# A change to a kernel

A Trainium2 kernel in raw Bass. Each change is traced through the code before it is run; then its result is given, and at the end why.

## The inputs

From the reference program:

~~~python
D_MODEL = 1024
BATCH = 1
SEQ = 256
DEPTH = 2
GRID_W = 64
CTX_LEN = 256
MIX_WIDTH = D_MODEL
N_BRANCH = 3
EPS = 1e-6
ROPE_THETA = 10000.0
SSD_HEAD_DIM = 64
SSD_HEADS = MIX_WIDTH // SSD_HEAD_DIM
SSD_GROUPS = 4
SSD_HPG = SSD_HEADS // SSD_GROUPS
SSD_STATE = 128
SSD_CONV = 5
SSD_CHUNK = 128
SSD_CONV_DIM = MIX_WIDTH + 2 * SSD_GROUPS * SSD_STATE
SSD_PROJ = MIX_WIDTH + SSD_CONV_DIM + 2 * SSD_HEADS
RWKV_HEAD_DIM = 64
RWKV_HEADS = MIX_WIDTH // RWKV_HEAD_DIM
RWKV_DECAY_LORA = 64
RWKV_AAA_LORA = 64
RWKV_GATE_LORA = 128
RWKV_GN_EPS = 64e-5
RWKV_PROJ = 3 * MIX_WIDTH + RWKV_DECAY_LORA + RWKV_AAA_LORA + RWKV_GATE_LORA
RWKV_SPLITS = [MIX_WIDTH, 2 * MIX_WIDTH, 3 * MIX_WIDTH, 3 * MIX_WIDTH + RWKV_DECAY_LORA, 3 * MIX_WIDTH + RWKV_DECAY_LORA + RWKV_AAA_LORA]
NA_HEAD_DIM = 64
NA_HEADS = MIX_WIDTH // NA_HEAD_DIM
NA_ROWS = 8
NA_COLS = 16
NA_QBLK = 16
NA_PROJ = 3 * MIX_WIDTH
GATE_PROJ = N_BRANCH * D_MODEL
MOE_GROUPS = 4
MOE_EXPERTS_PER_GROUP = 4
~~~

The reference program's inputs, by name, type and shape:

~~~text
x: float32 [1, 256, 1024]
c: float32 [1, 1024]
ctx: float32 [1, 256, 1024]
c_ctx: float32 [1024]
w_mod: float32 [2, 1024, 6144]
b_mod: float32 [2, 6144]
norm1_w: float32 [2, 1024]
norm2_w: float32 [2, 1024]
w_in: float32 [2, 1024, 12576]
ssd_conv_w: float32 [2, 5, 2048]
ssd_conv_b: float32 [2, 2048]
ssd_dt_bias: float32 [2, 2, 16]
ssd_a_log: float32 [2, 2, 16]
ssd_d: float32 [2, 16]
ssd_norm_w: float32 [2, 1024]
rwkv_mu: float32 [2, 3328]
rwkv_w0: float32 [2, 2, 1024]
rwkv_w2: float32 [2, 2, 64, 1024]
rwkv_a0: float32 [2, 2, 1024]
rwkv_a2: float32 [2, 2, 64, 1024]
rwkv_g2: float32 [2, 128, 1024]
rwkv_k_k: float32 [2, 1024]
rwkv_k_a: float32 [2, 1024]
rwkv_r_k: float32 [2, 16, 64]
rwkv_ln_w: float32 [2, 1024]
rwkv_ln_b: float32 [2, 1024]
na_rpb: float32 [2, 16, 15, 31]
w_branch: float32 [2, 3, 1024, 1024]
w_out: float32 [2, 1024, 1024]
moe_w_group: float32 [2, 1024, 4]
moe_b_group: float32 [2, 4]
moe_w_expert: float32 [2, 1024, 16]
moe_b_expert: float32 [2, 16]
moe_w_gate: float32 [2, 16, 1024, 768]
moe_w_up: float32 [2, 16, 1024, 768]
moe_w_down: float32 [2, 16, 768, 1024]
final_norm_w: float32 [1024]
~~~

## The kernel

This version passes the check below. Parts that the changes do not touch are left out, as marked.

~~~python
from collections import namedtuple
from contextlib import ExitStack, contextmanager
import numpy as np
import concourse.bass as bass
from concourse import mybir
F32 = mybir.dt.float32
ALU = mybir.AluOpType
ACT = mybir.ActivationFunctionType
AX = mybir.AxisListType
P = 128
D = 1024
KT = D // P
LC = 256
TT = 512
NT = TT // P
# ... lines 16 to 76 left out
    before = (j[:, None] < j[None]).astype(np.float32)
# ... lines 78 to 90 left out
    put("namask", np.tile(np.where(ok, 0.0, NEG), (2, 4)))
# ... lines 92 to 95 left out
    def __init__(self, eng, sem, turn=0, per=0, before=0):
        self.eng, self.sem, self.base, self.per, self.n = eng, sem, turn * per if per else 0, per, before
        self.before = before
# ... lines 99 to 110 left out
def phase(nc, names):
    _phase[0] += 1
    with ExitStack() as st:
        sems = namedtuple("Semaphores", names)(*(st.enter_context(nc.semaphore(f"{n}_{_phase[0]}")) for n in names.split()))
        yield sems
        for s in sems:
            nc.sync.sem_clear(s)
        nc.all_engine_barrier()
def const(k, name):
    at, n = CONSTS[name]
    return k.const[:, at:at + n]
def col(k, name, j=0, n=1):
    at, _ = COLS[name]
# ... lines 124 to 153 left out
        for dst, src in slab_parts(k, k.plans[0], h):
# ... lines 155 to 165 left out
    ask_next_slabs(k, sp, [(free[h], turns) for h in range(2)])
# ... lines 167 to 179 left out
def modulation(k):
    nc, l = k.nc, k.layer
    with ExitStack() as st:
        s = st.enter_context(phase(nc, "loaded0 loaded1 slab_free0 slab_free1 rows_done row_free turned silu_c vec"))
        sc = st.enter_context(nc.sbuf_tensor(f"silu_c{l}", [P, KT, 2], F32))
        rows = st.enter_context(nc.sbuf_tensor(f"mod_rows{l}", [2, 12, 512], F32))
        block = st.enter_context(nc.Block())
# ... lines 187 to 189 left out
        def _(sp):
            load_slabs(k, sp, s, k.d.w_mod[l], 0, TURNS)
        @block.scalar
        def _(act):
            nc.scalar.activation(sc[:], k.cvec[:], ACT.Silu).then_inc(s.silu_c, 1)
            act.sem_inc(s.row_free, 2)
            with act.Fori(0, TURNS) as it:
                for h in range(2):
                    act.wait_ge(s.rows_done, it * 2 + (h + 1))
                    nc.scalar.activation(rows[:, bass.ds(it * 2 + h, 1)], k.bank[1 + h][0:2].rearrange("p (o c) -> p o c", o=1), ACT.Copy)\
                        .then_inc(s.row_free, 1)
# ... lines 201 to 214 left out
                mm = nc.tensor.transpose(pm[:, j], rows[:, j // 4, P * (j % 4):P * (j % 4) + P], const(k, "ident")[0:2, 0:2])
# ... lines 216 to 227 left out
def norm(k, src, dst, t0, mode):
    nc, l = k.nc, k.layer
    n = TT - t0
    with ExitStack() as st:
# ... lines 232 to 236 left out
        block = st.enter_context(nc.Block())
        @block.scalar
        def _(act):
# ... lines 240 to 248 left out
            for m in range(KT):
                act.wait_ge(s.scaled, m + 1)
                for c in range(t0 // LC, 2):
                    nc.scalar.activation(dst[:, m, LC * c:LC * c + LC], xr[:, m % 2, LC * c:LC * c + LC], ACT.Identity,
                                         bias=k.mod[:, shift + m, c:c + 1],
                                         scale=k.nscale[:, mode, m, c:c + 1]).then_inc(s.moved, 1)
        @block.tensor
        def _(pe):
            for m in range(KT):
                pe.wait_ge(s.square, m + 1)
                nc.tensor.matmul(k.bank[0][:, 0:n], const(k, "ones"), sq[:, m % 2, t0:],
                                 start=m == 0, stop=m == KT - 1).then_inc(s.square_used, 1)
# ... lines 261 to 276 left out
def project(k, w, col0, tiles, dst, t0=0):
# ... lines 278 to 280 left out
        block = st.enter_context(nc.Block())
# ... lines 282 to 284 left out
        def _(sp):
            load_slabs(k, sp, s, w, col0, turns)
        @block.tensor
        def _(pe):
            multiply_slabs(pe, nc, s, k.ring, k.h[:, :, t0:], banks, turns)
        @block.scalar
        def _(act):
            act.sem_inc(s.bank_free, 4)
            with act.Fori(0, turns) as it:
                for j in range(8):
                    act.wait_ge(s.tile_done, it * 8 + (j + 1))
                    nc.scalar.activation(dst[:, bass.ds(it * 8 + j, 1), t0:], three(banks[j % 4], 1), ACT.Copy)\
                        .then_inc(s.bank_free, 1)
def merge(k, b, src, t0):
# ... lines 299 to 301 left out
    with ExitStack() as st:
        s = st.enter_context(phase(nc, "loaded0 loaded1 slab_free gate_done proj_done gate_free sig_done added"))
        sg = st.enter_context(nc.sbuf_tensor(f"sg{l}{b}", [P, 2, TT], F32))
        block = st.enter_context(nc.Block())
# ... lines 306 to 309 left out
        def _(sp):
            take_first_slabs(k, sp, (s.loaded0, s.loaded1), 32)
            for it in range(1, turns):
                for h in range(2):
                    sp.wait_ge(s.slab_free, 2 * it + h - 1)
                    loaded, at = (s.loaded0, s.loaded1)[h], 512 * it + 256 * h
                    sp.dma_start(slab(h)[:, 0], wg[:, :, C_GATE + D * b + at:C_GATE + D * b + at + 256]).then_inc(loaded, 16)
                    sp.dma_start(slab(h)[:, 1], wb[:, :, at:at + 256]).then_inc(loaded, 16)
            ask_next_slabs(k, sp, [(s.slab_free, 2 * turns - 1), (s.slab_free, 2 * turns)])
# ... lines 319 to 337 left out
        def _(act):
            act.sem_inc(s.gate_free, 2)
            with act.Fori(0, turns) as it:
                for t in range(4):
                    act.wait_ge(s.gate_done, it * 4 + (t + 1))
                    act.wait_ge(s.gate_free, it * 4 + (t + 1))
                    nc.scalar.activation(sg[:, t % 2, t0:], k.bank[t % 2][:, 0:n], ACT.Sigmoid).then_inc(s.sig_done, 1)
        @block.vector
        def _(v):
            with v.Fori(0, turns) as it:
                for t in range(4):
                    v.wait_ge(s.sig_done, it * 4 + (t + 1))
                    v.wait_ge(s.proj_done, it * 4 + (t + 1))
                    dst = k.acc[:, bass.ds(it * 4 + t, 1), t0:]
# ... lines 352 to 362 left out
        block = st.enter_context(nc.Block())
        banks = [b[:, t0:] for b in k.bank[0:4]]
        @block.sync
        def _(sp):
            load_slabs(k, sp, s, k.d.w_out[l], 0, 1)
        @block.tensor
        def _(pe):
            multiply_slabs(pe, nc, s, k.ring, k.acc[:, :, t0:], banks, 1)
        @block.vector
        def _(v):
            add_gated(nc, v, s, k, banks, 16, t0)
def add_gated(nc, v, s, k, banks, at, t0):
    v.sem_inc(s.bank_free, 4)
    for m in range(KT):
        v.wait_ge(s.tile_done, m + 1)
        for c in range(t0 // LC, 2):
            ins = nc.vector.scalar_tensor_tensor(k.x[:, m, LC * c:LC * c + LC], banks[m % 4][:, LC * c - t0:LC * c - t0 + LC],
                                                 k.mod[:, at + m, c:c + 1], k.x[:, m, LC * c:LC * c + LC], ALU.mult, ALU.add)
        ins.then_inc(s.bank_free, 1)
def conv_project(k, xbc):
    nc, l = k.nc, k.layer
    with ExitStack() as st:
        s = st.enter_context(phase(nc, STREAM + " padded taps conv_done taps_free"))
        raw = st.enter_context(nc.sbuf_tensor(f"raw{l}", [P, 2, 2, LC + 4], F32))
        cv = st.enter_context(nc.sbuf_tensor(f"conv{l}", [P, 2, 2, LC], F32))
        block = st.enter_context(nc.Block())
        banks = k.bank[0:4]
        @block.sync
        def _(sp):
            load_slabs(k, sp, s, k.d.w_in[l], C_XBC, 2)
        @block.tensor
        def _(pe):
            multiply_slabs(pe, nc, s, k.ring, k.h, banks, 2)
        def finish(act, it, j):
            act.wait_ge(s.conv_done, it * 8 + (j + 1))
            nc.scalar.activation(xbc[:, bass.ds(it * 8 + j, 1), :], cv[:, j % 2].rearrange("p a b -> p (a b)").rearrange("p (o c) -> p o c", o=1),
                                 ACT.Silu).then_inc(s.taps_free, 1)
        @block.scalar
        def _(act):
            act.sem_inc(s.bank_free, 4)
            act.wait_ge(s.taps, 1)
            with act.Fori(0, 2) as it:
                for j in range(8):
                    act.wait_ge(s.tile_done, it * 8 + (j + 1))
                    act.wait_ge(s.taps_free, it * 8 + (j + 1))
                    nc.scalar.activation(raw[:, j % 2, :, 2:2 + LC], three(banks[j % 4][:], 2), ACT.Copy).then_inc(s.padded, 1)
# ... lines 409 to 414 left out
        def _(v):
# ... lines 416 to 418 left out
            with v.Fori(0, 2) as it:
                do = Steps(v, s.taps, it, 40, 1)
                for j in range(8):
# ... lines 422 to 424 left out
                    for i in range(5):
                        w = cols[:, i, bass.ds(it * 8 + j, 1)]
                        src = raw[:, j % 2, :, i:i + LC]
# ... lines 428 to 434 left out
def prepare_ssd(k, xbc, xtok):
    nc, l = k.nc, k.layer
    with ExitStack() as st:
        s = st.enter_context(phase(nc, "swapped moved turned copied vec"))
        t1 = st.enter_context(nc.sbuf_tensor(f"rot{l}", [P, 2, LC], F32))
        block = st.enter_context(nc.Block())
        @block.tensor
        def _(pe):
# ... lines 443 to 447 left out
            for j in range(16):
# ... lines 449 to 452 left out
                    mm = nc.tensor.transpose(k.bank[4 + j % 4][:, P * q:P * q + P], xbc[:, f + q, P * tt:P * tt + P], const(k, "ident"))
                mm.then_inc(s.turned, 1)
        @block.vector
        def _(v):
            do = Steps(v, s.vec)
            for j in range(8):
                v.wait_ge(s.swapped, j + 1)
                u = xbc[:, 8 + j, LC:]
                nc.vector.tensor_tensor(t1[:, j % 2], k.bank[j % 2][:, 0:LC], const(k, "sin"), ALU.mult).then_inc(s.moved, 1)
                do.do(nc.vector.tensor_tensor(u, u, const(k, "cos"), ALU.mult))
                do.do(nc.vector.tensor_tensor(u, u, t1[:, j % 2], ALU.add))
        @block.scalar
        def _(act):
            for j in range(16):
                tt, f = j // 4, (j % 4) * 2
                act.wait_ge(s.turned, j + 1)
                nc.scalar.activation(xtok[:, tt, P * f:P * f + 2 * P], k.bank[4 + j % 4][:, 0:2 * P], ACT.Copy).then_inc(s.copied, 1)
# ... lines 470 to 475 left out
def decays(k, rows, bias):
    nc, l = k.nc, k.layer
    with ExitStack() as st:
# ... lines 479 to 482 left out
        block = st.enter_context(nc.Block())
# ... lines 484 to 486 left out
        def _(sp):
            sp.dma_start(wdt[:], k.d.w_in[l].rearrange("(kt p) c -> p kt c", p=P)[:, :, C_DT:C_DT + 32]).then_inc(s.loaded, 16)
            sp.dma_start(par[:], k.d.dt_par[l]).then_inc(s.loaded, 16)
        @block.tensor
        def _(pe):
# ... lines 492 to 497 left out
            pe.wait_ge(s.vec, VEC_COLUMNS)
            turned = k.bank[2][:, 0:384].rearrange("p (a c) -> p a c", c=16)
            for n, (which, d, t) in enumerate((w, d, t) for w in (NCUM, REST, DT) for d in range(2) for t in range(4)):
                mm = nc.tensor.matmul(turned[:, n], arr[:, which, d, P * t:P * t + P], const(k, "ident")[0:16, 0:16],
                                      start=True, stop=True)
            mm.then_inc(s.turned, 1)
        @block.scalar
        def _(act):
            do = Steps(act, s.act)
            act.wait_ge(s.vec, 2)
            do.do(nc.scalar.activation(arr[:, E], arr[:, LOGIT], ACT.Abs))
            do.do(nc.scalar.activation(arr[:, E], arr[:, E], ACT.Exp, scale=-1.0))
            do.do(nc.scalar.activation(arr[:, E], arr[:, E], ACT.Ln, bias=1.0))
            do.do(nc.scalar.activation(par[:, 2:4], par[:, 2:4], ACT.Exp))
        @block.vector
        def _(v):
# ... lines 514 to 534 left out
            for d in range(2):
                for t in range(4):
                    x = slice(P * t, P * t + P)
                    dst = rows[:, d, x]
# ... lines 539 to 550 left out
            for d in range(2):
                for n, (i, t, mid) in enumerate(ssd_segments(d, 0)):
                    dst = rows[:, d, TT + P * n:TT + P * n + P]
                    src = rows[:, d, P * t:P * t + P]
# ... lines 555 to 558 left out
            v.wait_ge(s.turned, 1)
            nc.vector.tensor_copy(bias[:].rearrange("p w d t c -> p (w d t c)"), k.bank[2][:, 0:384]).then_inc(s.turned, 1)
            v.wait_ge(s.turned, 2)
    with ExitStack() as st:
        s = st.enter_context(phase(nc, "stored"))
        block = st.enter_context(nc.Block())
        @block.sync
        def _(sp):
            sp.dma_start(k.d.ssd_rows, rows[:]).then_inc(s.stored, 16)
            sp.wait_ge(s.stored, 16)
def ssd_mix(k, xbc, xtok, bias, y, t0):
# ... lines 570 to 572 left out
    with ExitStack() as st:
        s = st.enter_context(phase(nc, "row0 row1 row_free c_ready c_done c_copied x_ready diag expd off weighed summed y_free vec vec2"))
        rowb = st.enter_context(nc.sbuf_tensor(f"rowb{l}", [P, 2, 2, 10 * P], F32))
        ebuf = st.enter_context(nc.sbuf_tensor(f"e{l}", [P, 2, 2, 10 * P], F32))
        cb = st.enter_context(nc.sbuf_tensor(f"cb{l}", [P, NT, TT], F32))
        bst = st.enter_context(nc.sbuf_tensor(f"bst{l}", [P, TT], F32))
        xst = st.enter_context(nc.sbuf_tensor(f"xst{l}", [P, 2, NT, P], F32))
        hb = st.enter_context(nc.sbuf_tensor(f"hbias{l}", [P, 2, 3, 2, NT], F32))
        block = st.enter_context(nc.Block())
# ... lines 582 to 600 left out
        def _(sp):
            with sp.Fori(0, GROUPS) as g:
                for hh in range(4):
                    sp.wait_ge(s.row_free, g * 4 + (hh + 1))
                    src = k.d.ssd_rows[bass.ds(g * 4 + hh, 1)].rearrange("h d c -> h (d c)").to_broadcast([P, 20 * P])
                    sp.dma_start(rowb[:, hh % 2].rearrange("p d c -> p (d c)"), src).then_inc((s.row0, s.row1)[hh % 2], 16)
        v = nc.vector
        def diagonal(g, hh):
# ... lines 609 to 611 left out
            v.tensor_copy(hb[:, buf].rearrange("p w d (t o) -> p (w d t) o", o=1),
                          bias[:].rearrange("p w d t c -> p (w d t) c")[:, :, bass.ds(g * 4 + hh, 1)]).then_inc(s.x_ready, 1)
            v.wait_ge(s.x_ready, h4)
            v.wait_ge((s.row0, s.row1)[buf], g * 32 + 16 * (hh // 2 + 1))
            for d in range(2):
                for i in tiles:
                    mask = const(k, "ssdmask")[:, P * d:P * d + P]
                    ins = v.scalar_tensor_tensor(e[:, d, P * i:P * i + P], rowb[:, buf, d, P * i:P * i + P],
                                                 hb[:, buf, 0, d, i:i + 1], mask, ALU.add, ALU.add)
            ins.then_inc(s.diag, 1)
        def weigh(g, hh):
# ... lines 623 to 625 left out
            for d in range(2):
                for i in tiles:
                    x = slice(P * i, P * i + P)
                    ins = v.scalar_tensor_tensor(e[:, d, x], e[:, d, x], hb[:, buf, 2, d, i:i + 1], cb[:, i, x], ALU.mult, ALU.mult)
                for i, t, q, w in runs(d):
                    x = slice(TT + P * q, TT + P * (q + w))
                    ins = v.scalar_tensor_tensor(e[:, d, x], e[:, d, x], hb[:, buf, 2, d, i:i + 1],
                                                 cb[:, i, P * t:P * (t + w)], ALU.mult, ALU.mult)
            ins.then_inc(s.weighed, 1)
            v.wait_ge(s.weighed, h4)
            v.sem_inc(s.row_free, 1)
        def skip(g, pair):
            f = g * 2 + pair
            v.wait_ge(s.summed, g * 4 + (2 * pair + 4))
            v.scalar_tensor_tensor(y[:, bass.ds(f, 1), t0:], xbc[:, bass.ds(f, 1), t0:], k.cols[:, l, bass.ds(f + COLS["ssd_d"][0], 1)],
                                   three(k.bank[4 + pair][:, 0:n], 1), ALU.mult, ALU.add).then_inc(s.y_free, 1)
        @block.vector
        def _(v):
# ... lines 644 to 646 left out
            with v.Fori(0, GROUPS) as g:
                nc.vector.tensor_copy(bst[:].rearrange("p (o c) -> p o c", o=1), xbc[:, bass.ds(g + 8, 1), :]).then_inc(s.c_ready, 1)
                for hh in range(4):
# ... lines 650 to 653 left out
                    weigh(g, hh)
# ... lines 655 to 658 left out
        def _(act):
            with act.Fori(0, GROUPS) as g:
                act.wait_ge(s.c_done, g + 1)
                for i in range(NT):
                    ins = nc.scalar.activation(cb[:, i, t0:], k.bank[i][:, 0:n], ACT.Copy).then_inc(s.c_copied, 1)
                for hh in range(4):
# ... lines 665 to 668 left out
                    nc.scalar.activation(e[:, :, lo:TT], e[:, :, lo:TT], ACT.Exp)
                    for d in range(2):
                        for i, q, w in sources(d):
                            x = slice(TT + P * q, TT + P * (q + w))
                            ins = nc.scalar.activation(e[:, d, x], rowb[:, hh % 2, d, x], ACT.Exp, bias=hb[:, hh % 2, 1, d, i:i + 1])
                    ins.then_inc(s.expd, 1)
        @block.tensor
        def _(pe):
            pe.sem_inc(s.summed, 2)
            pe.sem_inc(s.y_free, 2)
            with pe.Fori(0, GROUPS) as g:
                pe.wait_ge(s.c_ready, g + 1)
                for i in range(NT):
                    mm = nc.tensor.matmul(k.bank[i][:, 0:n].rearrange("p (o c) -> p o c", o=1), bst[:, P * i:P * i + P], xbc[:, bass.ds(g + 12, 1), t0:], start=True, stop=True)
                mm.then_inc(s.c_done, 1)
                for hh in range(4):
                    ps, e = k.bank[4 + hh // 2], ebuf[:, hh % 2]
                    pe.wait_ge(s.weighed, g * 4 + (hh + 1))
# ... lines 687 to 689 left out
                    jobs = [(i, i, 1, P * i, d) for d in range(2) for i in tiles]
                    jobs += [(i, t, w, TT + P * q, d) for d in range(2) for i, t, q, w in runs(d)]
                    for i, t, w, c, d in jobs:
                        mm = nc.tensor.matmul(ps[:, P * t - t0:P * (t + w) - t0], xst[:, hh % 2, i], e[:, d, c:c + P * w],
                                              start=first, stop=True, skip_group_check=True)
                        first = False
                    mm.then_inc(s.summed, 1)
def gate_by_z(k, y, t0):
    nc, l = k.nc, k.layer
    with ExitStack() as st:
        s = st.enter_context(phase(nc, STREAM + " silu_done multiplied"))
        zs = st.enter_context(nc.sbuf_tensor(f"zs{l}", [P, 2, TT], F32))
        block = st.enter_context(nc.Block())
        banks = [b[:, t0:] for b in k.bank[0:4]]
        @block.sync
        def _(sp):
            load_slabs(k, sp, s, k.d.w_in[l], C_Z, 1)
        @block.tensor
        def _(pe):
            multiply_slabs(pe, nc, s, k.ring, k.h[:, :, t0:], banks, 1)
        @block.scalar
        def _(act):
            act.sem_inc(s.bank_free, 4)
            for j in range(KT):
                act.wait_ge(s.tile_done, j + 1)
                if j >= 2:
                    act.wait_ge(s.multiplied, j - 1)
                nc.scalar.activation(zs[:, j % 2, t0:], banks[j % 4], ACT.Silu).then_inc(s.silu_done, 1)
                act.wait_ge(s.silu_done, j + 1)
                act.sem_inc(s.bank_free, 1)
        @block.vector
        def _(v):
            for j in range(KT):
                v.wait_ge(s.silu_done, j + 1)
                nc.vector.tensor_tensor(y[:, j, t0:], y[:, j, t0:], zs[:, j % 2, t0:], ALU.mult).then_inc(s.multiplied, 1)
def ssd_branch(k, t0):
    nc, l = k.nc, k.layer
    with ExitStack() as st:
        xbc = st.enter_context(nc.sbuf_tensor(f"xbc{l}", [P, 16, TT], F32))
        conv_project(k, xbc)
        xtok = k.acc[:].rearrange("p (t a) c -> p t (a c)", t=NT)
        prepare_ssd(k, xbc, xtok)
        bias = st.enter_context(nc.sbuf_tensor(f"dtcol{l}", [P, 3, 2, NT, 16], F32))
        with nc.sbuf_tensor(f"rows{l}", [16, 2, 10 * P], F32) as rows:
            decays(k, rows, bias)
        ssd_mix(k, xbc, xtok, bias, k.br, t0)
    gate_by_z(k, k.br, t0)
    k.normcol = lambda m: col(k, "ssd_norm", m)
    norm(k, k.br, k.br, t0, "cols")
    merge(k, 0, k.br, t0)
def project_tokens(k, dst):
    nc = k.nc
    with ExitStack() as st:
        s = st.enter_context(phase(nc, "loaded0 loaded1 done copied"))
        block = st.enter_context(nc.Block())
        @block.sync
        def _(sp):
            take_first_slabs(k, sp, (s.loaded0, s.loaded1), 16)
            ask_next_slabs(k, sp, [(s.done, 4), (s.done, 8)])
        @block.tensor
        def _(pe):
            for h in range(2):
                pe.wait_ge((s.loaded0, s.loaded1)[h], 16)
                for t in range(NT):
                    j = 4 * h + t
                    for kt in range(KT):
                        mm = nc.tensor.matmul(k.bank[j][:], k.h[:, kt, P * t:P * t + P], k.ring[:, h, kt], start=kt == 0, stop=kt == KT - 1)
                    mm.then_inc(s.done, 1)
        @block.scalar
        def _(act):
            for j in range(8):
                act.wait_ge(s.done, j + 1)
# ... lines 762 to 896 stand in the diff
        qk = st.enter_context(nc.sbuf_tensor(f"qk{l}", [P, 16, TT], F32))
        vtok = st.enter_context(nc.sbuf_tensor(f"vtok{l}", [P, NT, D], F32))
        project(k, k.d.w_in[l], C_Q, 16, qk)
        project_tokens(k, vtok)
        attend(k, qk, vtok, k.br, t0)
    merge(k, 2, k.br, t0)
def rwkv_low(k, low):
    nc, l = k.nc, k.layer
    with ExitStack() as st:
        s = st.enter_context(phase(nc, "loaded proj rawin vec shifted"))
        w = st.enter_context(nc.sbuf_tensor(f"wlow{l}", [P, KT, 2 * P], F32))
        raw = st.enter_context(nc.sbuf_tensor(f"rawlow{l}", [P, 2, 2, LC + 2], F32))
        block = st.enter_context(nc.Block())
        @block.sync
        def _(sp):
            sp.dma_start(w[:], k.d.w_in[l].rearrange("(kt p) c -> p kt c", p=P)[:, :, C_WA:C_WA + 2 * P]).then_inc(s.loaded, 16)
        @block.tensor
        def _(pe):
            pe.wait_ge(s.loaded, 16)
            for j in range(2):
                for kt in range(KT):
                    mm = nc.tensor.matmul(k.bank[j], w[:, kt, P * j:P * j + P], k.h[:, kt], start=kt == 0, stop=kt == KT - 1)
                mm.then_inc(s.proj, 1)
        @block.scalar
        def _(act):
            act.wait_ge(s.vec, 1)
            for j in range(2):
                act.wait_ge(s.proj, j + 1)
                nc.scalar.activation(raw[:, j, :, 1:1 + LC], three(k.bank[j], 2), ACT.Copy).then_inc(s.rawin, 1)
            act.wait_ge(s.vec, 1 + 6)
            nc.scalar.activation(low[0:64, 0], low[0:64, 0], ACT.Tanh)
            nc.scalar.activation(low[:, 1], low[:, 1], ACT.Sigmoid).then_inc(s.shifted, 1)
            act.wait_ge(s.shifted, 1)
        @block.vector
        def _(v):
            do = Steps(v, s.vec)
            do.do(nc.vector.memset(raw[:], 0.0))
            for j in range(2):
                v.wait_ge(s.rawin, j + 1)
                token_shift(nc, do, raw[:, j], three(low[:, j], 2), col(k, ("mu_wa", "mu_g")[j]))
def token_shift(nc, do, raw, out, mu):
    mid = raw[:, :, 1:1 + LC]
    do.do(nc.vector.tensor_tensor(out, raw[:, :, 0:LC], raw[:, :, 2:2 + LC], ALU.add))
    do.do(nc.vector.scalar_tensor_tensor(out, out, 0.5, mid, ALU.mult, ALU.subtract))
    do.do(nc.vector.scalar_tensor_tensor(out, out, mu, mid, ALU.mult, ALU.add))
STAGES = [
# ... lines 943 to 945 left out
    (("XT", "q0", "X", "vcopy"), ("q0", "XT", "q1", "copy")),
    (("o", "X", "n0", "eye"),),
    (("q1", "n0", "n1", "copy"), ("n0", "q1", "XT", "vcopy")),
    (("o", "n1", "q0", "eye"),),
    (("q0", "XT", "X", "copy"),),
]
SLOT = {"n0": 0, "n1": 1, "q0": 2, "q1": 3, "XT": 4, "X": 5, "o": 6}
MERGE32, MERGE64 = 4, 6
def stage_counts():
    prod, a, v, out = 0, 0, 0, {}
    for n, stage in enumerate(STAGES):
# ... lines 957 to 969 left out
def rwkv_heads(k, low, y, t0):
# ... lines 971 to 976 left out
    segs = slice(t0 // LC, 2)
    with ExitStack() as st:
        s = st.enter_context(phase(nc, "w_in w_free low_in low_free passed proj rawin derived pcd mid shifted kfd wa wa_in gate gate_in kksq kkn "
# ... lines 980 to 985 left out
        raw, rkv = sb("raw3", 3, 2, LC + 2), sb("rkv", 3, TT)
# ... lines 987 to 997 left out
        block = st.enter_context(nc.Block())
        win = k.d.w_in[l].rearrange("(kt p) c -> p kt c", p=P)
        one = lambda ap: ap.rearrange("p (o c) -> p o c", o=1)
        H = (slice(0, 64), slice(64, 128))
        eight = lambda ap: three(ap, 8)
        spread = lambda ap: one(ap).to_broadcast([P, NC, 64])
        eye64 = const(k, "eye64")
# ... lines 1005 to 1014 left out
        chunk = lambda c: slice(64 * c, 64 * c + 64)
        @block.sync
        def _(sp):
            def projection_weights(at):
                for j in range(3):
                    sp.dma_start(w3[:, j], win[:, :, bass.ds(at + (C_R + D * j), P)] if at is not None else win[:, :, C_R + D * j:C_R + D * j + P])\
# ... lines 1021 to 1037 left out
        def _(pe):
# ... lines 1039 to 1044 left out
            def hold(sem, count):
                pe.wait_ge(sem, count)
# ... lines 1047 to 1062 left out
            def gate_and_norm(c):
# ... lines 1064 to 1068 left out
                mm(k.bank[1], const(k, "headones"), tmp[:], start=True, stop=True).then_inc(s.kkn, 1)
            def tokens_and_gram(b, raws):
                pe.wait_ge(s.rawin, raws)
                pe.wait_ge(s.bonus_in, b(1, 1))
                mm(k.bank[0], const(k, "headones"), ks[:], start=True, stop=True).then_inc(s.bonus_d, 1)
# ... lines 1074 to 1146 left out
            Y = k.bank[4]
# ... lines 1148 to 1176 left out
            def mean(b):
                pe.wait_ge(s.ysum, b(1, 1))
                mm(k.bank[2][:, 0:n], const(k, "headones"), yb[:, t0:], start=True, stop=True).then_inc(s.mean_d, 1)
            def variance(b):
                pe.wait_ge(s.sq, b(1, 1))
                mm(k.bank[6][:, 0:n], const(k, "headones"), yq[:, t0:], start=True, stop=True).then_inc(s.var_d, 1)
# ... lines 1183 to 1244 left out
        def _(act):
            ac = nc.scalar.activation
            def keep(j, c, nth):
                act.wait_ge(s.proj, nth)
                act.wait_ge(s.shifted, c(3, (3, 1, 2)[j]))
                ac(raw[:, j, segs if j == 0 else slice(0, 2), 1:1 + LC],
                   k.bank[RAW_BANK[j]][:, WHOLE[j]:].rearrange("p (a c) -> p a c", c=LC), ACT.Copy).then_inc(s.rawin, 1)
            def keep_middle(c):
                act.wait_ge(s.pcd, c(1, 1))
                for j in (1, 2, 0):
                    ac(three(rkv[:, j], 2), raw[:, j, :, 1:1 + LC], ACT.Identity, scale=p1(KEEP + j)).then_inc(s.mid, 1)
            def decay_and_rate(z, c):
                act.wait_ge(s.wa, c(4, 2 * z + 2))
                ac(ld[:, z], k.bank[0], ACT.Sigmoid, bias=p1(W0 + z)).then_inc(s.wa_in, 1)
                ac(aa[:, z], k.bank[1], ACT.Sigmoid, bias=p1(A0 + z)).then_inc(s.wa_in, 1)
            def key_square(c):
                act.wait_ge(s.kfd, c(1, 1))
                ac(tmp[:], kf, ACT.Square, scale=p1(KK)).then_inc(s.kksq, 1)
            def gate(c, at):
                act.wait_ge(s.gate, c(1, 1))
                ac(y[:, at, t0:], one(k.bank[0][:, 0:n]), ACT.Copy).then_inc(s.gate_in, 1)
            def key_rates(c):
                act.wait_ge(s.wa_in, c(4, 4))
                for z in range(2):
                    ac(bb[:, 1, z], aa[:, z], ACT.Identity, bias=p1(KEEP_A), scale=p1(KA)).then_inc(s.sig, 1)
            def inverse_norm(c):
# ... lines 1271 to 1273 left out
                ac(tmp[:], tmp[:], ACT.Exp, scale=-0.5, bias=fixed[:, 0:1]).then_inc(s.invn, 1)
            def decay_powers(c):
                act.wait_ge(s.cen, c(1, 1))
                act.wait_ge(s.inner, c(2, 2))
                ac(ld[:], ci, ACT.Exp, scale=DECAY_SCALE).then_inc(s.grown, 1)
                ac(em[:], half[:], ACT.Exp, scale=-DECAY_SCALE)
                act.wait_ge(s.grown, c(1, 1))
                ac(cc[:], cc[:], ACT.Exp, scale=-DECAY_SCALE).then_inc(s.exps, 1)
            def tokens(b):
                act.wait_ge(s.tmade, b(14, 2))
                ac(vt[:], eight(k.bank[1]), ACT.Copy).then_inc(s.tok, 1)
                for z in range(2):
                    for j in range(2):
                        act.wait_ge(s.tmade, b(14, 2 * (2 * z + j) + 4))
                        ac(bkt[:, z, j], eight(k.bank[2 + 2 * z + j]), ACT.Copy).then_inc(s.tok, 1)
# ... lines 1289 to 1414 left out
        def _(v):
# ... lines 1416 to 1449 left out
            def keys(f, c):
# ... lines 1451 to 1473 left out
            def gram(m, b):
                for z in range(2):
                    for q in range(4):
                        job = 5 * z + q
                        v.wait_ge(s.gdone, b(16, 2 * (4 * z + q) + 2))
                        mask = const(k, "gmask")[:, P * z:P * z + P].rearrange("p (o c) -> p o c", o=1).to_broadcast([P, 4, P])
# ... lines 1480 to 1486 left out
            def inverse(b, g, z):
                first, _, _ = COUNTS[g, z]
                for j, (_, _, into, how) in enumerate(STAGES[g]):
# ... lines 1490 to 1492 left out
                    dst, bank = slot(z, into), eight(k.bank[2 + 3 * z + j])
# ... lines 1494 to 1610 left out
def rwkv_branch(k, t0):
    nc, l = k.nc, k.layer
    with nc.sbuf_tensor(f"low{l}", [P, 2, TT], F32) as low:
        rwkv_low(k, low)
        rwkv_heads(k, low, k.br, t0)
def route(k, rt, slots, t0):
# ... lines 1617 to 1619 left out
    with ExitStack() as st:
# ... lines 1621 to 1625 left out
        one = st.enter_context(nc.sbuf_tensor(f"r1{l}", [P, 8, nt, 1], F32))
# ... lines 1627 to 1630 left out
        block = st.enter_context(nc.Block())
# ... lines 1632 to 1634 left out
        def _(sp):
            sp.dma_start(wr[:], k.d.router_w[l].rearrange("(kt p) c -> p kt c", p=P)).then_inc(s.loaded, 16)
            sp.dma_start(br[:], k.d.router_b[l:l + 1].to_broadcast([P, 20])).then_inc(s.loaded, 16)
            sp.wait_ge(s.turned, 2)
            sp.dma_start(k.d.comb[:, t0:], row[:, t0:]).then_inc(s.stored, 16)
            sp.wait_ge(s.stored, 16)
# ... lines 1641 to 1656 left out
                mm = nc.tensor.transpose(k.bank[1][0:16, P * n:P * n + P], over[:, n], const(k, "ident"))
            mm = nc.tensor.transpose(k.bank[3][0:1, 0:P], last[:, 0:1], const(k, "ident"))
            mm.then_inc(s.logits, 1)
        @block.scalar
        def _(act):
            act.wait_ge(s.vec, 3)
            nc.scalar.activation(a[:, TMP], a[:, TMP], ACT.Exp).then_inc(s.act, 1)
            act.wait_ge(s.vec, 19)
            nc.scalar.activation(one[:, EX], one[:, EX], ACT.Exp).then_inc(s.act, 1)
# ... lines 1666 to 1723 left out
def turn_tokens(k, dst, t0):
    nc = k.nc
    with ExitStack() as st:
        s = st.enter_context(phase(nc, "turned copied"))
        block = st.enter_context(nc.Block())
        jobs = [(n, half) for n in range((TT - t0) // P) for half in range(2)]
        @block.tensor
        def _(pe):
            for j, (n, half) in enumerate(jobs):
                if j >= 4:
                    pe.wait_ge(s.copied, j - 3)
                for f in range(4):
                    mm = nc.tensor.transpose(k.bank[j % 4][:, P * f:P * f + P], k.h[:, 4 * half + f, t0 + P * n:t0 + P * n + P], const(k, "ident"))
                mm.then_inc(s.turned, 1)
        @block.scalar
        def _(act):
            for j, (n, half) in enumerate(jobs):
                act.wait_ge(s.turned, j + 1)
                nc.scalar.activation(dst[:, n, 512 * half:512 * half + 512], k.bank[j % 4], ACT.Copy).then_inc(s.copied, 1)
def experts(k, rt, tok, slots, t0):
    nc, l = k.nc, k.layer
    n, nt, C = TT - t0, (TT - t0) // P, slots
    with ExitStack() as st:
# ... lines 1747 to 1753 left out
        block = st.enter_context(nc.Block())
# ... lines 1755 to 1775 left out
        def _(v):
            def onehots(e):
                for t in range(nt):
                    iota, pos = const(k, "iota")[:, 0:C], rt.pos[:, t, e]
                    nc.vector.tensor_scalar(oh[:, t], iota, pos, None, ALU.is_equal)
                    ins = nc.vector.tensor_scalar(ohw[:, t], iota, pos, rt.w[:, t, e], ALU.is_equal, ALU.mult)
# ... lines 1782 to 1822 left out
        def _(pe):
            mm, turn, ident = nc.tensor.matmul, nc.tensor.transpose, const(k, "ident")
# ... lines 1825 to 1883 left out
        block = st.enter_context(nc.Block())
# ... lines 1885 to 1931 left out
        def _(act):
            left_over = act.value_load(flag[0:1, 0:1], min_val=0, max_val=1)
            with act.If(left_over > 0):
                with act.Fori(0, EXPERTS) as e:
                    for f in range(HT):
                        act.wait_ge(s.gate_done, e * HT + (f + 1))
                        act.wait_ge(s.gu_bank_free, e * HT + (f + 1))
                        nc.scalar.activation(sg[:, f % 2, t0:], k.bank[f % 2][:, 0:n], ACT.Silu).then_inc(s.silu_done, 1)
# ... lines 1940 to 1964 left out
        block = st.enter_context(nc.Block())
        @block.vector
        def _(v):
            for m in range(KT):
                for c in range(t0 // LC, 2):
                    x = k.x[:, m, LC * c:LC * c + LC]
                    nc.vector.scalar_tensor_tensor(x, k.acc[:, m, LC * c:LC * c + LC], k.mod[:, 40 + m, c:c + 1], x, ALU.mult, ALU.add).then_inc(s.added, 1)
            v.wait_ge(s.added, KT * (2 - t0 // LC))
# ... lines 1973 to 1976 left out
        block = st.enter_context(nc.Block())
        @block.vector
        def _(v):
            for buf, value in bufs:
                nc.vector.memset(buf, value).then_inc(s.cleared, 1)
            v.wait_ge(s.cleared, len(bufs))
# ... lines 1983 to 1985 left out
def program(nc, d):
    with ExitStack() as st:
# ... lines 1988 to 1993 left out
        k.bank = [st.enter_context(nc.psum_tensor(f"bank{i}", [P, 512], F32))[:] for i in range(8)]
        k.x, k.h, k.acc, k.br = (sb(n, [P, KT, TT]) for n in ("x", "h", "acc", "branch"))
        k.const, k.cols, k.rcols = sb("consts", [P, N_CONST]), sb("cols", [P, DEPTH, N_COL]), sb("rcols", [P, DEPTH, 8, N_RCOL])
# ... lines 1997 to 2001 left out
            def _(sp):
                for dst, src in ((k.x[:], d.xT.rearrange("(kt p) t -> p kt t", p=P)), (k.const[:], d.consts), (k.cols[:], d.cols),
                                 (k.rcols[:], d.rcols), (k.cvec[:], d.cvec), (k.final[:], d.final)):
                    sp.dma_start(dst, src).then_inc(s.loaded, 16)
                sp.wait_ge(s.loaded, 6 * 16)
        for l in range(DEPTH):
            k.layer = l
            t0 = LC if l == DEPTH - 1 else 0
            with nc.sbuf_tensor(f"ring{l}", [P, 2, KT, 512], F32) as ring:
# ... lines 2011 to 2019 left out
            with nc.sbuf_tensor(f"ringb{l}", [P, 2, KT, 512], F32) as ring:
# ... lines 2021 to 2027 left out
            with nc.sbuf_tensor(f"pos{l}", [P, NT, 18], F32) as pos, nc.sbuf_tensor(f"rw{l}", [P, NT, 18], F32) as rw:
# ... lines 2029 to 2040 left out
            def _(sp):
                sp.dma_start(d.out.rearrange("(kt p) t -> p kt t", p=P), k.h[:, :, LC:]).then_inc(s.stored, 16)
                sp.wait_ge(s.stored, 16)
# ... lines 2044 to 2072 left out
def kernel(**inputs):
# ... lines 2074 to 2078 left out
    d["ssd_rows"] = nc.dram_tensor("ssd_rows", [16, 2, 10 * P], F32).ap()
# ... lines 2080 to 2084 left out
~~~

## The check

Each version is built for the chip and then run in the instruction-level simulator with its race detector on. The run must end, and the outputs must be finite and agree with the reference within bounds. A version can fail by a data race, a semaphore race, a deadlock, NaN or inf, wrong values, a read of memory that it has not written, or a refusal by the build. The simulator fills memory that was never written with NaN and refuses most reads of bytes that still belong to an earlier tile. The race detector takes semaphore waits and drains, with what follows from them, as order. Queue order serves between TensorE's matmuls and transposes, except in the row-tile case below; on another engine it does not order a compute instruction's write after an earlier compute instruction's read, whatever the distance. It also counts as data races, when nothing orders them, two engines on one PSUM bank and 32-partition quadrant, reads included; two matmuls from different row tiles of one tiling mode into one bank and quadrant; and two Pool instructions in which different Q7 cores both read or both write the same 16 partitions, the cores being counted from each operand's start partition. A wait on an engine's compute instruction covers its earlier compute instructions. Most reads of SBUF or PSUM bytes last written under another tensor's name are refused, padding included.

## Change 1, to the kernel above

~~~diff
--- before.py
+++ after.py
@@ -762,135 +762,163 @@
                 nc.scalar.activation(dst[:, j % 4, 512 * (j // 4):512 * (j // 4) + 512], k.bank[j][:], ACT.Copy).then_inc(s.copied, 1)
 def attend(k, qk, vtok, y, t0):
     nc, l = k.nc, k.layer
-    qt = list(range(t0 // P, NT))
-    jobs = [(h, q) for h in range(2) for q in qt]
-    NJ = len(jobs)
-    NL = 4
-    with ExitStack() as st:
-        s = st.enter_context(phase(nc, "bias0 bias1 bias_free masked staged pair_free scores context_in latent_in maxed exped normed turned turned_out weighed out_done out_read vec"))
-        bias = st.enter_context(nc.sbuf_tensor(f"nabias{l}", [P, 2, 4, 4, 64], F32))
-        qst = st.enter_context(nc.sbuf_tensor(f"qst{l}", [P, TT], F32))
-        kst = st.enter_context(nc.sbuf_tensor(f"kst{l}", [P, TT], F32))
-        vst = st.enter_context(nc.sbuf_tensor(f"vst{l}", [P, 2, NT, P], F32))
-        sc = st.enter_context(nc.sbuf_tensor(f"sc{l}", [P, 2, TT], F32))
-        pt = st.enter_context(nc.sbuf_tensor(f"pt{l}", [P, 2, NT, P], F32))
-        mx = st.enter_context(nc.sbuf_tensor(f"mx{l}", [P, 2, 4], F32))
+    order = [q for q in (2, 0, 3, 1) if q >= t0 // P]
+    units = [(f, q) for f in range(KT) for q in order]
+    NU = len(units)
+    with ExitStack() as st:
+        s = st.enter_context(phase(nc, "bias0 bias1 cleared added masked scores scored exped recip turned turned_out weighed ready ysaved yturned"))
+        bias = st.enter_context(nc.sbuf_tensor(f"nabias{l}", [P, 2, 4, TT], F32))
+        sc = st.enter_context(nc.sbuf_tensor(f"sc{l}", [P, 4, TT], F32))
+        pt = st.enter_context(nc.sbuf_tensor(f"pt{l}", [P, 3, NT, P], F32))
+        ysb = st.enter_context(nc.sbuf_tensor(f"ysb{l}", [P, 2, P], F32))
+        mx = st.enter_context(nc.sbuf_tensor(f"mx{l}", [P, 4, 3], F32))
         block = st.enter_context(nc.Block())
+        S = k.bank[0:4]
+        T = k.bank[4:6]
+        Y = k.bank[6:8]
         def keys(q):
             return TT if q >= 2 else LC
+        last_unit = {f: max(u for u in range(NU) if units[u][0] == f) for f in range(KT)}
         @block.sync
         def _(sp):
-            def load(f, b, sem):
+            sp.wait_ge(s.cleared, 1)
+            for f in range(KT):
+                if f >= 2:
+                    sp.wait_ge(s.scored, 2 * last_unit[f - 2] + 2)
                 for h in range(2):
                     for q in range(2):
                         for rr in range(2):
                             r = 2 * q + rr
-                            src = k.d.na_bias[l, bass.ds(2 * f + h, 1), 3 - r:7 - r].rearrange("o i c k -> c (o i) k")
-                            sp.dma_start(bias[64 * rr:64 * rr + 64, b, 2 * h + q], src).then_inc(sem, 16)
-            with sp.Fori(0, KT // 2) as it:
-                for b in range(2):
-                    sp.wait_ge(s.bias_free, it * 2 + (b + 1))
-                    load(it * 2 + b, b, (s.bias0, s.bias1)[b])
+                            src = k.d.na_bias[l, 2 * f + h, 3 - r:7 - r].rearrange("i c k -> c i k")
+                            dst = bias[64 * rr:64 * rr + 64, f % 2, 2 * h + q, LC:].rearrange("p (r c) -> p r c", r=4)
+                            sp.dma_start(dst, src).then_inc((s.bias0, s.bias1)[f % 2], 16)
         @block.gpsimd
         def _(pool):
-            pool.sem_inc(s.bias_free, 2)
-            with pool.Fori(0, KT // 2) as it:
-                for b in range(2):
-                    pool.wait_ge((s.bias0, s.bias1)[b], it * 128 + 128)
-                    mask = const(k, "namask").rearrange("p (o c) -> p o c", o=1).to_broadcast([P, 4, 256])
-                    dst = bias[:, b].rearrange("p j r c -> p j (r c)")
-                    nc.gpsimd.tensor_tensor(dst, dst, mask, ALU.add).then_inc(s.masked, 1)
-        def pair_turns(eng):
-            return eng.Fori(0, KT // 2)
-        v = nc.vector
-        def finish_scores(f, b, n):
-            h, q = jobs[n]
-            j = f * NJ + n
-            v.wait_ge(s.context_in, j + 1)
-            if q >= 2:
-                v.wait_ge(s.masked, f + 1)
-                v.tensor_tensor(sc[:, n % 2, LC:], k.bank[n % 2][:, LC:], bias[:, b, 2 * h + q - 2].rearrange("p r c -> p (r c)"), ALU.add)\
-                    .then_inc(s.latent_in, 1)
-                v.wait_ge(s.latent_in, f * NL + (2 * h + q - 1))
-            v.tensor_reduce(mx[:, n % 2, 0:1], sc[:, n % 2, 0:keys(q)], AX.X, ALU.max).then_inc(s.vec, 1)
-            v.wait_ge(s.vec, f * (2 * NJ) + (2 * n + 2 - (n > 0)))
-            v.tensor_scalar(mx[:, n % 2, 1:2], mx[:, n % 2, 0:1], -1.0, None, ALU.mult).then_inc(s.maxed, 1)
-        def normalise(f, n):
-            h, q = jobs[n]
-            j = f * NJ + n
-            v.wait_ge(s.exped, j + 1)
-            v.reciprocal(mx[:, n % 2, 3:4], mx[:, n % 2, 2:3]).then_inc(s.vec, 1)
-            v.wait_ge(s.vec, f * (2 * NJ) + (2 * n + 4 - (n == NJ - 1)))
-            v.tensor_scalar(sc[:, n % 2, 0:keys(q)], sc[:, n % 2, 0:keys(q)], mx[:, n % 2, 3:4], None, ALU.mult).then_inc(s.normed, 1)
-            v.wait_ge(s.turned, j + 1)
-            v.tensor_copy(pt[:, n % 2].rearrange("p t c -> p (t c)")[:, 0:keys(q)], k.bank[2 + n % 2][:, 0:keys(q)]).then_inc(s.turned_out, 1)
+            nc.gpsimd.memset(bias[:], 0.0).then_inc(s.cleared, 1)
+            for f in range(KT):
+                pool.wait_ge((s.bias0, s.bias1)[f % 2], 128 * (f // 2) + 128)
+                mask = const(k, "namask").rearrange("p (o c) -> p o c", o=1).to_broadcast([P, 4, 256])
+                dst = bias[:, f % 2, :, LC:]
+                nc.gpsimd.tensor_tensor(dst, dst, mask, ALU.add).then_inc(s.added, 1)
+                pool.wait_ge(s.added, f + 1)
+                nc.gpsimd.tensor_scalar(dst, dst, 8.0, None, ALU.mult).then_inc(s.masked, 1)
+        @block.tensor
+        def _(pe):
+            def scores(u):
+                f, q = units[u]
+                if u >= 2:
+                    pe.wait_ge(s.scored, 2 * u - 2)
+                for h in range(2):
+                    hs = slice(64 * h, 64 * h + 64)
+                    nc.tensor.matmul(S[2 * (u % 2) + h][:, 0:keys(q)], qk[hs, f, P * q:P * q + P], qk[hs, 8 + f, 0:keys(q)],
+                                     start=True, stop=True).then_inc(s.scores, 1)
+            def turn(j):
+                _, q = units[j // 2]
+                pe.wait_ge(s.exped, j + 1)
+                if j >= 2:
+                    pe.wait_ge(s.turned_out, j - 1)
+                for t in range(keys(q) // P):
+                    mm = nc.tensor.transpose(T[j % 2][:, P * t:P * t + P], sc[:, j % 4, P * t:P * t + P], const(k, "ident"))
+                mm.then_inc(s.turned, 1)
+            def weigh(j):
+                u, h = j // 2, j % 2
+                f, q = units[u]
+                pe.wait_ge(s.turned_out, j + 1)
+                if h == 0 and u >= 2:
+                    pe.wait_ge(s.yturned, u - 1)
+                for t in range(keys(q) // P):
+                    mm = nc.tensor.matmul(Y[u % 2][:, 64 * h:64 * h + 64], pt[:, j % 3, t], vtok[:, t, P * f + 64 * h:P * f + 64 * h + 64],
+                                          start=t == 0, stop=t == keys(q) // P - 1)
+                mm.then_inc(s.weighed, 1)
+                if h:
+                    turn_y(u)
+            def turn_y(u):
+                if u:
+                    pe.wait_ge(s.ysaved, 2 * u)
+                    nc.tensor.transpose(Y[u % 2][:, P:2 * P], ysb[:, (u - 1) % 2], const(k, "ident")).then_inc(s.ready, 1)
+            scores(0)
+            for u in range(NU):
+                if u + 1 < NU:
+                    scores(u + 1)
+                turn(2 * u)
+                if u:
+                    weigh(2 * u - 1)
+                turn(2 * u + 1)
+                weigh(2 * u)
+            weigh(2 * NU - 1)
+            if NU >= 2:
+                pe.wait_ge(s.yturned, NU - 1)
+            turn_y(NU)
+        @block.scalar
+        def _(act):
+            def powers(j):
+                _, q = units[j // 2]
+                act.wait_ge(s.scored, j + 1)
+                nc.scalar.activation(sc[:, j % 4, 0:keys(q)], sc[:, j % 4, 0:keys(q)], ACT.Exp, scale=-1.0, bias=mx[:, j % 4, 0:1],
+                                     accum_out=mx[:, j % 4, 1:2]).then_inc(s.exped, 1)
+            def turned(j):
+                _, q = units[j // 2]
+                act.wait_ge(s.turned, j + 1)
+                if j >= 3:
+                    act.wait_ge(s.weighed, j - 2)
+                nc.scalar.activation(pt[:, j % 3].rearrange("p t c -> p (t c)")[:, 0:keys(q)], T[j % 2][:, 0:keys(q)], ACT.Copy).then_inc(s.turned_out, 1)
+            powers(0)
+            powers(1)
+            for j in range(2 * NU):
+                turned(j)
+                if j + 2 < 2 * NU:
+                    powers(j + 2)
         @block.vector
         def _(v):
-            v.sem_inc(s.pair_free, 1)
-            nc.vector.memset(vst[:], 0.0).then_inc(s.vec, 1)
-            v.wait_ge(s.vec, 1)
-            with pair_turns(v) as it:
-                for b in range(2):
-                    f = it * 2 + b
-                    v.wait_ge(s.pair_free, f + 1)
-                    one = lambda ap: ap.rearrange("p (o c) -> p o c", o=1)
-                    nc.vector.tensor_scalar(one(qst[:]), qk[:, bass.ds(f, 1), :], 0.125, None, ALU.mult)
-                    nc.vector.tensor_copy(one(kst[:]), qk[:, bass.ds(f + 8, 1), :])
-                    for h in range(2):
-                        ins = nc.vector.tensor_copy(vst[:, h, :, 64 * h:64 * h + 64], vtok[:, :, bass.ds(f * P + 64 * h, 64)])
-                    ins.then_inc(s.staged, 1)
-                    for n in range(NJ + 1):
-                        if n < NJ:
-                            finish_scores(f, b, n)
-                        if n:
-                            normalise(f, n - 1)
-                    v.sem_inc(s.bias_free, 1)
-                    v.wait_ge(s.out_done, f + 1)
-                    nc.vector.tensor_copy(y[:, bass.ds(f, 1), t0:], one(k.bank[4][:, t0:])).then_inc(s.out_read, 1)
-        @block.scalar
-        def _(act):
-            with pair_turns(act) as it:
-                for b in range(2):
-                    f = it * 2 + b
-                    for n in range(NJ + 1):
-                        if n < NJ:
-                            act.wait_ge(s.scores, f * NJ + (n + 1))
-                            nc.scalar.activation(sc[:, n % 2, 0:LC], k.bank[n % 2][:, 0:LC], ACT.Copy).then_inc(s.context_in, 1)
-                        if n:
-                            m, used = n - 1, keys(jobs[n - 1][1])
-                            act.wait_ge(s.maxed, f * NJ + n)
-                            nc.scalar.activation(sc[:, m % 2, 0:used], sc[:, m % 2, 0:used], ACT.Exp, bias=mx[:, m % 2, 1:2],
-                                                 accum_out=mx[:, m % 2, 2:3]).then_inc(s.exped, 1)
-        @block.tensor
-        def _(pe):
-            with pair_turns(pe) as it:
-                for b in range(2):
-                    f = it * 2 + b
-                    pe.wait_ge(s.staged, f + 1)
-                    def scores(n):
-                        h, q = jobs[n]
-                        hs = slice(64 * h, 64 * h + 64)
-                        nc.tensor.matmul(k.bank[n % 2][:, 0:keys(q)], qst[hs, P * q:P * q + P], kst[hs, 0:keys(q)],
-                                         start=True, stop=True).then_inc(s.scores, 1)
-                    scores(0)
-                    scores(1)
-                    for n, (h, q) in enumerate(jobs):
-                        j = f * NJ + n
-                        pe.wait_ge(s.normed, j + 1)
-                        for t in range(keys(q) // P):
-                            mm = nc.tensor.transpose(k.bank[2 + n % 2][:, P * t:P * t + P], sc[:, n % 2, P * t:P * t + P], const(k, "ident"))
-                        mm.then_inc(s.turned, 1)
-                        if n + 2 < NJ:
-                            scores(n + 2)
-                        pe.wait_ge(s.turned_out, j + 1)
-                        for t in range(keys(q) // P):
-                            mm = nc.tensor.matmul(k.bank[4][:, P * q:P * q + P], vst[:, h, t], pt[:, n % 2, t],
-                                                  start=(n == 0 and t == 0), stop=True, skip_group_check=True)
-                        if n == NJ - 1:
-                            mm.then_inc(s.out_done, 1)
-                    pe.wait_ge(s.out_done, f + 1)
-                    pe.wait_ge(s.out_read, f + 1)
-                    pe.sem_inc(s.pair_free, 1)
+            def score(j):
+                u, h = j // 2, j % 2
+                f, q = units[u]
+                v.wait_ge(s.scores, j + 1)
+                if q >= 2:
+                    v.wait_ge(s.masked, f + 1)
+                    add = bias[:, f % 2, 2 * h + q - 2]
+                else:
+                    add = bias[:, 0, 0, 0:LC]
+                if j >= 4:
+                    v.wait_ge(s.turned, j - 3)
+                    v.wait_ge(s.recip, j - 3)
+                nc.vector.tensor_tensor_reduce(sc[:, j % 4, 0:keys(q)], S[2 * (u % 2) + h][:, 0:keys(q)], add, -0.125, 3.0e38, ALU.add, ALU.min,
+                                               mx[:, j % 4, 0:1]).then_inc(s.scored, 1)
+            def inverse_sum(j):
+                v.wait_ge(s.exped, j + 1)
+                if j >= 4:
+                    v.wait_ge(s.ysaved, j - 3)
+                nc.vector.reciprocal(mx[:, j % 4, 2:3], mx[:, j % 4, 1:2]).then_inc(s.recip, 1)
+            def save(j):
+                u, h = j // 2, j % 2
+                v.wait_ge(s.weighed, 2 * u + 2)
+                if u:
+                    v.wait_ge(s.ready, u)
+                v.wait_ge(s.recip, j + 1)
+                nc.vector.tensor_scalar(ysb[:, u % 2, 64 * h:64 * h + 64], Y[u % 2][:, 64 * h:64 * h + 64], mx[:, j % 4, 2:3], None, ALU.mult)\
+                    .then_inc(s.ysaved, 1)
+            def save_turned(u):
+                f, q = units[u - 1]
+                v.wait_ge(s.ready, u)
+                nc.vector.tensor_copy(y[:, f, P * q:P * q + P], Y[u % 2][:, P:2 * P]).then_inc(s.yturned, 1)
+            def finish(u):
+                save(2 * u)
+                save(2 * u + 1)
+                if u:
+                    save_turned(u)
+            v.wait_ge(s.cleared, 1)
+            score(0)
+            score(1)
+            for u in range(NU):
+                if u + 1 < NU:
+                    score(2 * u + 2)
+                    score(2 * u + 3)
+                inverse_sum(2 * u)
+                inverse_sum(2 * u + 1)
+                if u:
+                    finish(u - 1)
+            finish(NU - 1)
+            save_turned(NU)
 def natten_branch(k, t0):
     nc, l = k.nc, k.layer
     with ExitStack() as st:
~~~

### Trace

1. The diff, hunk by hunk.
 - Setup: units (f, q) with q from `(2, 0, 3, 1)` filtered by t0, so NU is 32 (t0=0) or 16 (t0=256). `bias` grows to [P,2,4,512], `sc` to 4 slots, `pt` to 3; `ysb` is new; `qst`, `kst`, `vst` go. Banks: S 0-3, T 4-5, Y 6-7.
 - SP: unrolled bias DMAs into `bias[..., LC:]`.
 - Pool: memset, mask add, times 8.
 - PE: `scores`, `turn`, `weigh`, `turn_y`.
 - ACT: Exp with sum, T to `pt`.
 - DVE: `tensor_tensor_reduce`, reciprocal, `save`, `save_turned`.

2. Space. Old: 8+2+2+4+4+4 = 24 KiB plus `mx`. New: 16+8+6+1 = 31 KiB plus `mx`. With x/h/acc/br 64, ring 32, qk 32 and vtok 16 this is 175 KiB, with constants and columns still to add. They would need about 33 KiB to reach roughly 208. Their full size is not printed; the named tables are 64 to 256 columns each, so an overflow is not indicated.

3. Bias. `nc.gpsimd.memset(bias[:], 0.0)` increments `cleared`; SP and DVE wait for it. Each f issues 2·2·2 = 8 DMAs of 16, which is 128. f=0 waits for bias0 ≥ 128, f=2 for 256, f=7 for bias1 ≥ 512, always the full sum. Could f=2 increments satisfy the f=0 wait? SP issues f=2 only after `scored` ≥ 2*last_unit[0]+2 = 8 (t0=0). Those scores include q=2, which waited for `masked` ≥ 1, after Pool passed 128. Ordered. The same chain protects the bias buffer from overwriting. Shapes: destination [64,4,64], source "i c k -> c i k" [64,4,64]; they agree.

4. Pool dependencies. The add waits for the DMA, and the multiply has `pool.wait_ge(s.added, f + 1)`. All operands start at partition 0, so cores keep their own partitions. GpSimd touches SBUF only. Columns 0:LC stay zero, so the q<2 addend `bias[:, 0, 0, 0:LC]` was written by the memset under this name, and later DMAs use disjoint bytes.

5. Arithmetic. The old logit is 0.125·qk + b, with b the bias plus mask. The new one stores -0.125·(qk + 8b) = -logit and takes the minimum, which is -max. `ACT.Exp, scale=-1.0, bias=mx[..., 0:1]` gives exp(logit - max). This presumes the reduce means (in0 op0 in1)·scale with an initial 3.0e38; the factor 8 and the sign fit that reading exactly. It takes one PSUM input and one SBUF input, which is legal. NEG's value is left out; a factor 8 matters only near the fp32 limit.

6. Score banks. h=0 uses partitions 0:64 and banks 0/2; h=1 uses 64:128 and banks 1/3. No bank receives two row tiles. Rewriting at unit u waits for `scored` ≥ 2u-2, both reads of unit u-2. Is a DVE read covered when two row tiles are adjacent? Each matmul has its own increment, and score(j) waits for j+1, the one belonging to its matmul. The Trainium skill's TensorE page says matmuls start and end in program order even when packed in different row groups, so count 2u+1 cannot come from h=1. The rule of the check about queue order across row tiles concerns memory; no memory is shared between these pairs.

7. `sc` and `mx` slots j%4. score(4) waits for `turned` ≥ 1 and `recip` ≥ 1: transpose 0 has read sc slot 0, Exp 0 has read mx column 0, and reciprocal 0 has read column 1. ACT rewrites column 1 in powers(4) after `scored` ≥ 5, thus after that recip. Column 2 is rewritten by inverse_sum(4) after `ysaved` ≥ 1, save(0) having read it. j=33 likewise waits for 30, which is index 29. No same-engine write relies on queue order after a read.

8. `pt` and T. turned(3) rewrites pt slot 0 after `weighed` ≥ 1; turn(2) rewrites T[0] after `turned_out` ≥ 1. PE waits for `turned_out` ≥ j+1 before reading pt. ACT alone reads T, so no third engine meets it.

9. Y banks, the densest sharing. Y[u%2] holds unit u in 0:128 and the transpose of unit u-1 in 128:256. PE order at u=2: scores(3), turn(4), weigh(3), turn_y(1), turn(5), weigh(4). Could DVE read Y[1] while turn_y(1) writes its upper half? save(2) waits for `weighed` ≥ 4 and `ready` ≥ 1, so it starts after turn_y(1). Could weigh(4) write Y[0] while DVE reads unit 0? turn_y(1) waited for `ysaved` ≥ 2, both saves of Y[0]. For Y[1], weigh(6) waits for `yturned` ≥ 2, and save_turned(2) is queued after save(2), save(3) and save_turned(1), the Y[1] readers. Unit 0 has no transpose beside it in Y[0], and for this bank its saves need only `weighed` ≥ 2. The last transpose, turn_y(NU), writes Y[0] after `yturned` ≥ NU-1; every Y[0] reader is earlier.

10. Written bits. weigh h=0 and h=1 are consecutive complete groups in one bank. The start of h=1 clears bits, not data, and h=0 is finished by then. turn_y accumulates nothing. Start marks therefore spoil no open sum.

11. `ysb`. save of unit u writes slot u%2; the earlier reader is turn_y(u-1), covered by `ready` ≥ u. turn_y reads after `ysaved` ≥ 2u. Both halves are written before the 128-wide read.

12. Deadlock, middle trip u. PE weigh(2u) waits for `yturned` ≥ u-1, given by finish(u-1) in DVE trip u. Before it DVE needs:
 - scores ≥ 2u+4: scores(u+1) is at the head of PE trip u;
 - turned ≥ 2u: PE trip u-1;
 - exped ≥ 2u+2: ACT powers(2u+1) follows turned(2u-1), which needs `weighed` ≥ 2u-3;
 - weighed ≥ 2u and `ready` ≥ u-1: weigh(2u-1) and turn_y(u-1), both before weigh(2u).
 Nothing depends on weigh(2u). Start: trip 0 has no such wait. End: weigh(2NU-1) needs `turned_out` 2NU; turn_y(NU-1) needs `ysaved` 2NU-2, from finish(NU-2) in trip NU-1; then `yturned` NU-1 from finish(NU-1), and save_turned(NU) after `ready` NU. It closes.

13. Output mapping. Y is [query, feature], normalised per query partition, turned to [feature, query] and stored at `y[:, f, P*q:...]`. t0=256 keeps q=2,3 and leaves the unused half alone, as intended. sc and pt are read only over keys(q), the columns written.

14. Weighing. No fault was found. The riskiest access is the DVE read of Y beside the transpose in the same bank, closed by `v.wait_ge(s.ready, u)`. What remains open is the exact contract of `tensor_tensor_reduce`, the unprinted SBUF total, and the adjacent row-tile increments. The forecast is a pass.

Verdict before the run: it passes the check (chance of passing: 72 in 100).

### Result

The version passed the check. It also gave the right result on a Trainium2 chip.

## Why change 1 passed

A near version was refused by the build:

~~~text
ValueError: I-3051: Engine Pool is invalid for TensorScalarPtr instruction. Must be DVE. A scalar_tensor_tensor runs only on the Vector engine (DVE), and the compiler refuses the program. Use nc.vector.scalar_tensor_tensor
  line 2046, in program: natten_branch(k, t0)
  line 929, in natten_branch: attend(k, qk, vtok, k.br, t0)
  line 795, in attend: @block.gpsimd
  line 802, in _: nc.gpsimd.scalar_tensor_tensor(dst, dst, 8.0, mask, ALU.mult, ALU.add).then_inc(s.masked, 1)
~~~

From that version to this one:

~~~diff
--- before.py
+++ after.py
@@ -767,5 +767,5 @@
     NU = len(units)
     with ExitStack() as st:
-        s = st.enter_context(phase(nc, "bias0 bias1 cleared masked scores scored exped recip turned turned_out weighed ready ysaved yturned"))
+        s = st.enter_context(phase(nc, "bias0 bias1 cleared added masked scores scored exped recip turned turned_out weighed ready ysaved yturned"))
         bias = st.enter_context(nc.sbuf_tensor(f"nabias{l}", [P, 2, 4, TT], F32))
         sc = st.enter_context(nc.sbuf_tensor(f"sc{l}", [P, 4, TT], F32))
@@ -800,5 +800,7 @@
                 mask = const(k, "namask").rearrange("p (o c) -> p o c", o=1).to_broadcast([P, 4, 256])
                 dst = bias[:, f % 2, :, LC:]
-                nc.gpsimd.scalar_tensor_tensor(dst, dst, 8.0, mask, ALU.mult, ALU.add).then_inc(s.masked, 1)
+                nc.gpsimd.tensor_tensor(dst, dst, mask, ALU.add).then_inc(s.added, 1)
+                pool.wait_ge(s.added, f + 1)
+                nc.gpsimd.tensor_scalar(dst, dst, 8.0, None, ALU.mult).then_inc(s.masked, 1)
         @block.tensor
         def _(pe):
@@ -890,9 +892,7 @@
             def save(j):
                 u, h = j // 2, j % 2
-                v.wait_ge(s.weighed, j + 1)
-                if h and u:
+                v.wait_ge(s.weighed, 2 * u + 2)
+                if u:
                     v.wait_ge(s.ready, u)
-                elif u >= 2:
-                    v.wait_ge(s.ready, u - 1)
                 v.wait_ge(s.recip, j + 1)
                 nc.vector.tensor_scalar(ysb[:, u % 2, 64 * h:64 * h + 64], Y[u % 2][:, 64 * h:64 * h + 64], mx[:, j % 4, 2:3], None, ALU.mult)\
~~~

The place that could most easily break the build is the Pool preparation of `bias`. Scores are formed before scaling, so the bias must carry a factor 8 that `-0.125` later cancels. Adding the mask and scaling looks like one fused instruction. The near version wrote it as `nc.gpsimd.scalar_tensor_tensor(dst, dst, 8.0, mask, ALU.mult, ALU.add)`, and the build refused it: "Engine Pool is invalid for TensorScalarPtr instruction. Must be DVE". That message states the deciding rule; the Trainium skill does not.

This version splits the work into `nc.gpsimd.tensor_tensor(dst, dst, mask, ALU.add)`, a form the earlier passing kernel already issued from Pool, and `nc.gpsimd.tensor_scalar(dst, dst, 8.0, None, ALU.mult)`. The build accepted both.

The split creates a read after a write on `dst`. `pool.wait_ge(s.added, f + 1)`, with the new `added` semaphore, orders it. DVE reads these columns only after `masked`, which the second instruction alone increments: one per f, as `v.wait_ge(s.masked, f + 1)` expects.

The result is 8·(bias + mask). The near form would have given 8·bias + mask, an eighth of the mask after scaling; its numerical effect was not run. The last hunk is a separate repair that the message does not concern. The near `save` of h=0 waited only for `weighed` ≥ 2u+1, so DVE could have read Y[u%2] while the h=1 matmuls still wrote that bank; this version waits for 2u+2 and for `ready` ≥ u. The near version stopped at the build, so that overlap was not run. SBUF space, the score arithmetic and the remaining waits held in the run.

The trace in hindsight. The forecast was right. Step 3 closed the 128 counts per f and step 4 the wait on `added` between the two Pool instructions; steps 6 to 12 closed the bank, slot and deadlock counts. Step 4 had a gap: it checked memory and partitions, but not whether Pool may run each instruction, which is where the near version failed. Step 2 rested on unprinted table sizes, and step 5 on a guess at `tensor_tensor_reduce` and on an unprinted NEG. The pass and the right result on the chip settle that these held here. The row-tile increment doubt caused no failure in the run; step 6 closed it from the Trainium skill's TensorE page, by program-order completion of matmuls.

To carry over. When a change gives Pool a new fused elementwise instruction, check that the engine accepts that instruction as well as its operands' memory. When the work is split in two on the same buffer, look for the wait between the halves and see that only the second signals the consumer.
